# A change to a kernel

A Trainium2 kernel in raw Bass. Each change is traced through the code before it is run; then its result is given, and at the end why.

## The inputs

From the reference program:

~~~python
D_MODEL = 1024
BATCH = 1
SEQ = 256
DEPTH = 2
CTX_LEN = 256
GRID_W = 64
EPS = 1e-6
ROPE_BASE = 10000.0
Q_BLOCK = 128
MLA_HEADS = 8
MLA_Q_RANK = 384
MLA_KV_RANK = 256
MLA_NOPE = 64
MLA_ROPE = 32
MLA_V = 64
MLA_SCALE = (MLA_NOPE + MLA_ROPE) ** -0.5
GLA_HEADS = 4
GLA_DK = 64
GLA_DV = 128
GLA_GATE_RANK = 16
GLA_GATE_TAU = 16.0
GLA_CHUNK = 64
GLA_QK_W = GLA_HEADS * GLA_DK
GLA_V_W = GLA_HEADS * GLA_DV
NA_HEADS = 8
NA_HEAD_DIM = 64
NA_KH = 8
NA_KW = 16
NA_W = NA_HEADS * NA_HEAD_DIM
NA_SCALE = NA_HEAD_DIM ** -0.5
FFN_HIDDEN = ((8 * D_MODEL + 3 * 256 - 1) // (3 * 256)) * 256
N_BRANCH = 3
MLA_OUT_W = MLA_HEADS * MLA_V
A_SPLITS = (MLA_Q_RANK, MLA_KV_RANK, MLA_ROPE)
B_SPLITS = (GLA_QK_W, GLA_QK_W, GLA_V_W, GLA_V_W, GLA_GATE_RANK, GLA_GATE_RANK)
C_SPLITS = (NA_W, NA_W, NA_W)
GROUP_SPLITS = (sum(A_SPLITS), sum(B_SPLITS), sum(C_SPLITS), N_BRANCH * D_MODEL)
IN_WIDTH = sum(GROUP_SPLITS)
_first_inputs = first_inputs
HEAD_DIM = 64
WINDOW = 128
def setup_inputs(seed=0):
    out = dict(first_inputs(seed))
    for name, value in second_inputs(seed + 1).items():
        if name != "x":
            out[name + "_2"] = value
    return out
def setup_inputs(seed=0):
    import zlib
    import numpy as np
    out = dict(_drawn_inputs(seed))
    spreads = {}
    factors = {'diff_subln_g_2': 8.0, 'swa_sink_2': 8.0}
    for name, (base, spread) in spreads.items():
        noise = np.random.default_rng([zlib.crc32(name.encode()), seed]).standard_normal(out[name].shape)
        drawn = base * np.exp(spread * noise) if base else spread * noise
        out[name] = __import__('jax').numpy.asarray(drawn.astype(out[name].dtype))
    for name, factor in factors.items():
        out[name] = (out[name] * factor).astype(out[name].dtype)
    return out
~~~

## The kernel

This version passes the check below. Parts that the changes do not touch are left out, as marked.

~~~python
import math
from contextlib import ExitStack, contextmanager
import numpy as np
import concourse.bass as bass
from concourse import mybir
F32, F32R, BF16, I32 = mybir.dt.float32, mybir.dt.float32r, mybir.dt.bfloat16, mybir.dt.int32
ALU, ACT, AX = mybir.AluOpType, mybir.ActivationFunctionType, mybir.AxisListType
P = 128
D, KD = 1024, 8
S, T = 256, 512
L = 2
QR, KVR, NOPE, ROPE, HD = 384, 256, 64, 32, 64
QH = NOPE + ROPE
HEADS = 8
F, FT = 2816, 22
GRID_W, NA_KH, NA_KW = 64, 8, 16
EPS1, EPS2 = 1e-6, 1e-5
ALPHA = (2.0 * L) ** 0.25
# ... lines 19 to 82 left out
    def tick(self, label=None, by=1):
        self.count += by
        if label is not None:
            self.marks[label] = (self.count, 0, 1)
        return self.sem, by
    def mark(self, label):
        self.marks[label] = (self.count, 0, 1)
    def at(self, label, turn=None):
        if self.known is None:
            return self.sem, 1
        base, per, n = self.known[label]
        if turn is None:
            return self.sem, base + per * (n - 1)
        return self.sem, turn * per + base if per else base
def program(nc, a, out, known):
    signals = {}
    with ExitStack() as stack:
# ... lines 100 to 116 left out
        pe_done, act_done = signal("pe_done"), signal("act_done")
        dve_done, pool_done = signal("dve_done"), signal("pool_done")
# ... lines 119 to 125 left out
        panel_used = sem("panel_used")
# ... lines 127 to 131 left out
        def at(offset, name, shape, dt=F32):
            n = int(np.prod(shape[1:])) * (2 if dt == BF16 else 4)
            t = nc.alloc_sbuf_tensor_at(name, shape, dt, offset=offset)
            return t, offset + ((n + 31) // 32) * 32
        def sb(name, shape, dt=F32):
            t, place[0] = at(place[0], name, shape, dt)
            return t
# ... lines 139 to 142 left out
        xh, xl = sb("xh", [P, KD, T], F32R), sb("xl", [P, KD, T], F32R)
        par = sb("par", [P, 2 * P + 48])
        mod = sb("mod", [P, 2 * L, 48])
# ... lines 146 to 152 stand in the diff
        gln = sb("gln", [P, L, P])
        wg = sb("wg", [P, 512])
        stat = sb("stat", [P, T])
        sq = sb("sq", [P, 2, T])
        y = sb("y", [P, 12, T])
        scratch = place[0]
        y_at = scratch - 12 * T * 4
        modt, _ = at(y_at, "modt", [P, 48 * P])
        gates, _ = at(y_at - 3 * T * 4, "gates", [P, 3, T])
# ... lines 162 to 164 left out
        def col(name, k):
            return par[:, PAR[name][0] + k:PAR[name][0] + k + 1]
        psum = stack.enter_context(nc.psum_tensor("psum", [P, 8, 512], F32))
        bank = [psum[:, b, :] for b in range(8)]
# ... lines 169 to 184 left out
        ytok, _ = at(y_at + 4 * T * 4, "ytok", [P, 4, 512])
        downs, _ = at(o_att, "downs", [P, 5, T])
        rt, _ = at(y_at + 8 * T * 4, "rt", [P, S])
        st8, _ = at(y_at + 9 * T * 4, "st8", [P, 16])
# ... lines 189 to 194 left out
        ktok, _ = at(y_at + 8 * T * 4, "ktok", [P, 4, S])
# ... lines 196 to 198 left out
        expc, _ = at(y_at + 10 * T * 4, "expc", [P, 2, T])
        o_t = o
        lr, _ = at(o_t, "lr", [P, T])
# ... lines 202 to 209 left out
        nk, o = at(o, "nk", [P, 4, T])
# ... lines 211 to 216 left out
        o = scratch
        yh, o = at(o, "yh", [P, 12, T], F32R)
        mt, o = at(o, "mt", [P, 3, T])
# ... lines 220 to 226 stand in the diff
        hidh, o = at(o, "hidh", [P, 2, 2, S], F32R)
        hidl, o = at(o, "hidl", [P, 2, 2, S], F32R)
# ... lines 229 to 238 left out
        rtmp, o = at(o, "rtmp", [P, 2, S])
# ... lines 240 to 242 left out
        ytok2, _ = at(y_at + 14 * S * 4, "ytok2", [P, 2, D])
        ed, o = at(o, "ed", [P, 2, T])
        top = max(top, o)
        f2, _ = at(y_at, "f2", [P, 14, S])
# ... lines 247 to 254 stand in the diff
        def const2(name):
            o_, n = CONST[name]
# ... lines 257 to 265 left out
        def mod_panel(l, j, first):
            c0 = 256 * j + 768 * first
# ... lines 268 to 294 left out
        def ffn_panels(w_in, w_out, last=False):
# ... lines 296 to 307 left out
        base = {}
# ... lines 309 to 329 left out
        def load_panel(sp, parts, p0, per, it):
# ... lines 331 to 335 left out
            for n, ((c0, nk, width), src) in enumerate(parts):
                dst = raw[slot][:, c0:c0 + nk * width].rearrange("p (k n) -> p k n", k=nk)
                last = n == len(parts) - 1
# ... lines 339 to 343 left out
        def split_act(act, p0, per=0, it=0, turns=1):
# ... lines 345 to 349 left out
            if p0 >= 3:
                act.wait_ge(panel_used, it * per + (p0 - 2))
            act.activation(whi[slot][:, 0:size], raw[slot][:, 0:size], ACT.Copy).then_inc(hi_ready, 1)
        def split_lo(eng, sem_, cols, p0, per, it, turns):
# ... lines 354 to 358 left out
            c0, c1 = cols(sizes[p0])
            eng.tensor_tensor(wlo[slot][:, c0:c1], raw[slot][:, c0:c1], whi[slot][:, c0:c1].bitcast(F32),
                              ALU.subtract).then_inc(sem_, 1)
        def split_dve(dve, p0, per=0, it=0, turns=1):
            split_lo(dve, lo_ready, lambda n: (0, dve_cols(n)), p0, per, it, turns)
        def split_pool(pool, p0, per=0, it=0, turns=1):
            split_lo(pool, lo_ready_pool, lambda n: (dve_cols(n), n), p0, per, it, turns)
        def open_panel(pe, p0, per=0, it=0):
# ... lines 367 to 375 stand in the diff
            return last
        ENG = {"pe": pe_done, "act": act_done, "dve": dve_done, "pool": pool_done}
        def stage(eng, me, name, prev):
            for other, s_ in ENG.items():
                if prev is not None:
                    eng.wait_ge(*s_.at(("end", prev)))
        def end(me, name):
            ENG[me].mark(("end", name))
        def pe_sum(pe, tag, nk, bk, cols):
            for k in range(nk):
                pe.wait_ge(*act_done.at((tag, "sq", k)))
                pe.matmul(bank[bk][:, cols], ones[:], sq[:, k % 2, cols], start=k == 0, stop=k == nk - 1
                          ).then_inc(*pe_done.tick((tag, "sum", k)))
        def act_squares(act, tag, srcs, cols, eps_i, n_feat, bk, ready):
            for k, s_ in enumerate(srcs):
                ready(k)
                if k >= 2:
                    act.wait_ge(*pe_done.at((tag, "sum", k - 2)))
                act.activation(sq[:, k % 2, cols], s_, ACT.Square).then_inc(*act_done.tick((tag, "sq", k)))
            act.wait_ge(*pe_done.at((tag, "sum", len(srcs) - 1)))
            act.activation(stat[:, cols], bank[bk][:, cols], ACT.Sqrt, bias=eps[:, eps_i:eps_i + 1],
                           scale=1.0 / n_feat).then_inc(*act_done.tick((tag, "std")))
        def dve_rstd(dve, tag, cols):
            dve.wait_ge(*act_done.at((tag, "std")))
            dve.reciprocal(stat[:, cols], stat[:, cols]).then_inc(*dve_done.tick((tag, "rstd")))
            dve.wait_ge(*dve_done.at((tag, "rstd")))
        KINDS = ((0, slice(0, S)), (1, slice(S, T)))
# ... lines 403 to 405 left out
        def mla_items(l):
            lat = [(hd, q, 0, T) for hd in range(HEADS) for q in range(2)]
            ctx = [(hd, q, S, S) for hd in range(HEADS) for q in (2, 3)] if l < L - 1 else []
# ... lines 409 to 419 stand in the diff
                for k in range(nk):
                    c = slice(P * tok, P * tok + P)
                    pe.matmul(dst, lhs_h[:, k, c], vh(k), start=k == 0, stop=False, skip_group_check=True)
                    pe.matmul(dst, lhs_h[:, k, c], vl(k), start=False, stop=False, skip_group_check=True)
                    last = pe.matmul(dst, lhs_l[:, k, c], vh(k), start=False, stop=k == nk - 1, skip_group_check=True)
                return last
            pe.wait_ge(*pool_done.at("setup"))
# ... lines 427 to 434 left out
            for j, n in enumerate((P, 82, 48)):
# ... lines 436 to 448 stand in the diff
                        m.then_inc(*pe_done.tick((l_tag, "mm", g)))
                return g0 + len(tiles)
            def generic_t(l_tag, p, toks, g0, banks=(4, 5, 6, 7)):
                open_panel(pe, p)
                for i, t in enumerate(toks):
                    g = g0 + i
                    if g >= len(banks):
                        pe.wait_ge(*dve_done.at((l_tag, "ev", g - len(banks))))
                    m = proj_t(p, t, 8, xh, xl, bank[banks[g % len(banks)]][:, 0:256],
                               lambda w_: (lambda k: w_[:, 256 * k:256 * k + 256]))
                    if i == len(toks) - 1:
                        m.then_inc(panel_used, 1)
                    else:
                        m.then_inc(*pe_done.tick((l_tag, "mm", g)))
# ... lines 463 to 492 left out
            def turn_y(tag, toks, src, n_tiles=4, engine=None):
                for i, t in enumerate(toks):
                    for b in range(n_tiles // 4):
# ... lines 496 to 498 left out
                            pe.wait_ge(*dve_done.at((tag, "turned", g - 2)))
# ... lines 500 to 516 stand in the diff
                    pe.wait_ge(hid_hi, it * step + pair_end)
                    pe.wait_ge(hid_lo, it * step + pair_end)
                    for j in range(2):
                        for n in range(8):
                            w0 = 1024 * j + P * n
                            dst = bank[n // 2][:, S * (n % 2):S * (n % 2) + S]
                            pe.matmul(dst, hi[:, w0:w0 + P], hidh[:, s_, j, :], start=False, stop=False, skip_group_check=True)
                            pe.matmul(dst, hi[:, w0:w0 + P], hidl[:, s_, j, :], start=False, stop=False, skip_group_check=True)
                            m = pe.matmul(dst, lo[:, w0:w0 + P], hidh[:, s_, j, :], start=False, stop=False, skip_group_check=True)
                    m.then_inc(panel_used, 1)
                def body(p, per, it, t, step):
                    hidden(0, p, per, it, t, step)
                    hidden(1, p + 1, per, it, t + 1, step)
                    output(p + 2, per, it, t, step, 0)
# ... lines 531 to 537 stand in the diff
                    body(p0 + 2, 6, it, t0 + 2, 4)
                if last:
                    body(p0 + 2 + 24, 0, 0, t0 + 18, 0)
                output(p0 + 32, 0, 0, t0 + 22, 0, 0)
            site = [0]
            for l in range(L):
# ... lines 544 to 546 left out
                def mod_turn(p, per, it, taken):
                    for j in range(3):
                        hi, lo = open_panel(pe, p + j, per, it)
# ... lines 550 to 557 left out
                        m.then_inc(panel_used, 1)
                def mod_rows(tiles, part):
                    for n in tiles:
                        m = pe.transpose(bank[4][:, 2 * n:2 * n + 2], modt[0:2, P * n:P * n + P], ident[0:2, 0:2])
                    m.then_inc(*pe_done.tick(("mod", l, "turn", part)))
# ... lines 563 to 568 left out
                stage(pe, "pe", ("norm1", l), ("mod", l))
                mod_rows(range(16, 48), 1)
                pe_sum(pe, ("norm1", l), 8, 6, slice(0, T))
# ... lines 572 to 580 stand in the diff
                pe.wait_ge(*dve_done.at((tg, "ev", 5)))
                pe.matmul(bank[7][0:QH, 0:S], const("rot1", QH)[:, 0:QH], kr[0:QH, 0:S], start=True, stop=True
# ... lines 583 to 760 left out
                with repeat(pe, 8) as it:
                    hi, lo = open_panel(pe, p0, 3, it)
# ... lines 763 to 770 left out
                    gate(1024, 1, hi, lo).then_inc(panel_used, 1)
                    hi, lo = open_panel(pe, p0 + 1, 3, it)
# ... lines 773 to 775 left out
                    branch(1536, 4, 4, hi, lo).then_inc(panel_used, 1)
                    hi, lo = open_panel(pe, p0 + 2, 3, it)
                    branch(0, 5, 8, hi, lo).then_inc(panel_used, 1)
# ... lines 779 to 786 left out
                stage(pe, "pe", ("norm2", l), ("out", l))
                pe_sum(pe, ("norm2", l), 8, 6, slice(0, TM))
# ... lines 789 to 798 stand in the diff
            stage(pe, "pe", "block2", ("ffn", L - 1))
            pe_sum(pe, "final", 8, 6, slice(0, S))
# ... lines 801 to 820 stand in the diff
                            g = generic_f(tg, p0 + 6 + j, [(0, P), (P, P)], 8, 256, slice(0, S), xh, xl, g)
                        open_panel(pe, p0 + 8)
# ... lines 823 to 826 left out
                        for t in range(2):
# ... lines 828 to 830 left out
                            if t == 1:
                                m.then_inc(panel_used, 1)
# ... lines 833 to 847 left out
                        prev = tg
# ... lines 849 to 876 left out
                        for j in range(4):
                            g = generic_f(tg, base[tg] + j, [(0, P), (P, P)], 8, 256, slice(0, S), xh, xl, g)
                        layer_norm_pe(tg)
# ... lines 880 to 892 stand in the diff
                        m = pe.transpose(bank[2 * t + b][:, c * P:(c + 1) * P], h[:, 4 * b + c, P * t:P * t + P], ident)
                    m.then_inc(*pe_done.tick(("oT", 2 * t + b)))
            end("pe", "store")
        def product(eng, tag, p, i, n, g):
            if i == n - 1:
                eng.wait_ge(panel_used, p + 1)
# ... lines 899 to 901 left out
        def _(act):
            def step(p, per=0, it=0, turns=1):
                split_act(act, p + 2, per, it, turns)
            act.wait_ge(*pool_done.at("setup"))
# ... lines 906 to 914 left out
            def norm_hi(tag, nk, src, dst, parts, rdy):
                for k in range(nk):
                    act.wait_ge(*dve_done.at((tag, "t", k)))
                    for cols, bias in parts(k):
                        if bias is None:
                            m = act.activation(dst(k, cols), src(k, cols), ACT.Copy)
                        else:
                            m = act.activation(dst(k, cols), src(k, cols), ACT.Identity, bias=bias)
                    m.then_inc(*act_done.tick((tag, "hi", k)))
# ... lines 924 to 952 left out
            def ffn(tag, p0, t0, last=False):
                def hidden(c, p, per, it, t, nstep, s_, turns):
                    step(p, per, it, turns)
                    act.wait_ge(panel_used, it * per + (p + 1))
                    if t >= 2:
                        act.wait_ge(hid_done, it * nstep + (t - 1))
                    act.activation(sg[:, c, :], bank[4 + c][:, 0:S], ACT.Silu).then_inc(silu_done, 1)
                    act.wait_ge(hid_done, it * nstep + (t + 1))
                    act.activation(hidh[:, s_, c, :], hidf[:, c, :], ACT.Copy).then_inc(hid_hi, 1)
                def body(p, per, it, t, nstep, turns):
                    for half in range(2):
                        hidden(0, p + 3 * half, per, it, t + 2 * half, nstep, 1 - half, turns)
                        hidden(1, p + 1 + 3 * half, per, it, t + 1 + 2 * half, nstep, 1 - half, turns)
                        step(p + 2 + 3 * half, per, it, turns)
                hidden(0, p0, 0, 0, t0, 0, 0, 1)
                hidden(1, p0 + 1, 0, 0, t0 + 1, 0, 0, 1)
                n = 4 if last else 5
                with repeat(act, n) as it:
                    body(p0 + 2, 6, it, t0 + 2, 4, n)
                if last:
                    body(p0 + 26, 0, 0, t0 + 18, 0, 1)
                step(p0 + 32)
            site = [0]
            for l in range(L):
# ... lines 977 to 983 left out
                end("act", ("mod", l))
# ... lines 985 to 991 stand in the diff
                p0 = base["mla", l]
                stage(act, "act", tg, ("norm1", l))
                TM = mix_tokens(l)
# ... lines 995 to 997 left out
                for name, n_, c_, off, bk, dst in (("q", 3, slice(0, TM), 0, 6, qdh), ("kv", 2, slice(0, T), 3, 5, kvh)):
# ... lines 999 to 1005 left out
                    act.activation(stat[:, c_], bank[bk][:, c_], ACT.Sqrt, bias=eps[:, 0:1],
                                   scale=1.0 / (P * n_)).then_inc(*act_done.tick((t2, "std")))
                    for k in range(n_):
                        act.wait_ge(*dve_done.at((t2, "t", k)))
                        act.activation(dst[:, k, c_], downs[:, off + k, c_], ACT.Copy).then_inc(*act_done.tick((t2, "hi", k)))
# ... lines 1011 to 1097 left out
                with repeat(act, 8) as it:
                    for j in range(3):
                        step(p0 + j, 3, it, 8)
                        if j == 0:
                            act.wait_ge(panel_used, it * 3 + (p0 + 1))
                            act.wait_ge(merged, it + m0)
                            for b in range(2):
                                act.activation(gates[:, b, 0:TM], bank[b][:, 0:TM], ACT.Sigmoid).then_inc(gate_ready, 1)
                        if j == 1:
                            act.wait_ge(panel_used, it * 3 + (p0 + 2))
                            act.activation(gates[:, 2, 0:TM], bank[2][:, 0:TM], ACT.Sigmoid).then_inc(gate_ready, 1)
# ... lines 1109 to 1112 left out
                act.wait_ge(panel_used, base[tg])
                for k in range(8):
                    act.activation(xh[:, k, 0:TM], mf[:, k, 0:TM], ACT.Copy).then_inc(*act_done.tick((tg, "mh", k)))
                for j in range(4):
                    step(base[tg] + j)
                end("act", tg)
# ... lines 1119 to 1125 stand in the diff
                    tg = ("ffn", l, part)
                    stage(act, "act", tg, ("norm2", l) if part == 0 else ("ffn", l, part - 1))
                    ffn(tg, base[tg], FT * site[0])
# ... lines 1129 to 1136 left out
            act.activation(ast[:, 0:2 * L], ast[:, 0:2 * L], ACT.Exp).then_inc(*act_done.tick("lam exp"))
            act_squares(act, "final", [h[:, k, 0:S] for k in range(8)], slice(0, S), 0, D, 6, lambda k: None)
            for k in range(8):
                act.wait_ge(*dve_done.at(("final", "t", k)))
                act.activation(xh[:, k, 0:S], h[:, k, 0:S], ACT.Copy).then_inc(*act_done.tick(("final", "hi", k)))
            end("act", "block2")
# ... lines 1143 to 1150 stand in the diff
                    act.activation(xh[:, k, 0:S], h[:, k, 0:S], ACT.Identity, bias=col("ln_b_2", ln_col(tg) + k)
                                   ).then_inc(*act_done.tick((tg, "hi", k)))
            for l in range(L):
                for which in (1, 2):
                    if which == 2:
# ... lines 1156 to 1180 left out
                        for i in range(2):
                            for b in range(2):
                                g = 2 * i + b
                                act.wait_ge(*pe_done.at(((tg, "y"), "turn", g)))
                                act.activation(xh[:, 4 * b:4 * b + 4, P * i:P * i + P], bank[6 + g % 2].rearrange("p (c n) -> p c n", c=4),
                                               ACT.Copy).then_inc(*act_done.tick((tg, "turned hi", g)))
# ... lines 1187 to 1193 left out
                        prev = tg
                    tg = ("ffn%d" % which, l)
                    stage(act, "act", tg, prev)
# ... lines 1197 to 1206 stand in the diff
            stage(act, "act", "store", prev)
            end("act", "store")
        @block.vector
        def _(dve):
            def step(p, per=0, it=0, turns=1):
                split_dve(dve, p + 2, per, it, turns)
            dve.wait_ge(*pool_done.at("setup"))
            for g in range(8):
                t, half = g // 2, g % 2
# ... lines 1216 to 1229 left out
            def modulated_norm(tg, l, tile0, cols_n):
                w = "norm1_w" if tile0 == 0 else "norm2_w"
                for v in range(2):
                    m = dve.scalar_tensor_tensor(mul[:, v, :], mod[:, 2 * l + v, tile0 + 8:tile0 + 16], 1.0,
                                                 par[:, PAR[w][0] + 8 * l:PAR[w][0] + 8 * l + 8], ALU.add, ALU.mult)
# ... lines 1235 to 1252 stand in the diff
                    if n < N:
                        hook(n)
# ... lines 1255 to 1257 left out
                        if it_.get("bias") is not None:
                            c0, c1 = it_["bias_cols"]
                            dve.tensor_tensor(b[:, c0:c1], b[:, c0:c1], it_["bias"], ALU.add).then_inc(*dve_done.tick((tag, "biased", n)))
# ... lines 1261 to 1308 left out
            def ffn(tag, p0, t0, last=False):
                def hidden(c, p, per, it, t, nstep, s_, turns):
                    step(p, per, it, turns)
                    dve.wait_ge(silu_done, it * nstep + (t + 1))
                    if t >= 2:
                        dve.wait_ge(hid_hi, it * nstep + (t - 1))
                    dve.tensor_tensor(hidf[:, c, :], sg[:, c, :], bank[4 + c][:, S:2 * S], ALU.mult).then_inc(hid_done, 1)
                    dve.wait_ge(hid_hi, it * nstep + (t + 1))
                    dve.tensor_tensor(hidl[:, s_, c, :], hidf[:, c, :], hidh[:, s_, c, :].bitcast(F32), ALU.subtract).then_inc(hid_lo, 1)
                def body(p, per, it, t, nstep, turns):
                    for half in range(2):
                        hidden(0, p + 3 * half, per, it, t + 2 * half, nstep, 1 - half, turns)
                        hidden(1, p + 1 + 3 * half, per, it, t + 1 + 2 * half, nstep, 1 - half, turns)
                        step(p + 2 + 3 * half, per, it, turns)
                hidden(0, p0, 0, 0, t0, 0, 0, 1)
                hidden(1, p0 + 1, 0, 0, t0 + 1, 0, 0, 1)
                n = 4 if last else 5
                with repeat(dve, n) as it:
                    body(p0 + 2, 6, it, t0 + 2, 4, n)
                if last:
                    body(p0 + 26, 0, 0, t0 + 18, 0, 1)
                step(p0 + 32)
# ... lines 1331 to 1336 left out
            site = [0]
            for l in range(L):
                stage(dve, "dve", ("mod", l), "load" if l == 0 else ("ffn", l - 1))
                p0 = base["mod", l]
                def mod_turn(p, per, it, turns, cols):
                    for j in range(3):
                        step(p + j, per, it, turns)
                        dve.wait_ge(panel_used, it * per + (p + j + 1))
                        dve.tensor_copy(modt[0:2, cols(j)], bank[5 + j][0:2, 0:S]).then_inc(mod_taken, 1)
                def mod_bias(tiles, part):
                    dve.wait_ge(*pe_done.at(("mod", l, "turn", part)))
                    o_ = PAR["b_mod"][0] + 48 * l
                    n0, n1 = tiles[0], tiles[-1] + 1
                    turned = bank[4][:, 0:96].rearrange("p (n v) -> p v n", v=2)
                    for v in range(2):
                        m = dve.tensor_tensor(mod[:, 2 * l + v, n0:n1], turned[:, v, n0:n1], par[:, o_ + n0:o_ + n1], ALU.add)
                    m.then_inc(*dve_done.tick(("mod", l, "vectors", part)))
                    dve.wait_ge(*dve_done.at(("mod", l, "vectors", part)))
                mod_turn(p0, 0, 0, 1, lambda j: slice(S * j, S * j + S))
                with repeat(dve, 7) as it:
                    mod_turn(p0 + 3, 3, it, 7, lambda j: bass.ds(it * (3 * S) + (3 + j) * S, S))
                mod_bias(range(16), 0)
# ... lines 1359 to 1366 stand in the diff
                stage(dve, "dve", tg, ("norm1", l))
                TM = mix_tokens(l)
                OT = TM // P
# ... lines 1370 to 1614 left out
            for n in range(2):
# ... lines 1616 to 1620 left out
                for i, c_ in enumerate((P1, P2, P3)):
                    dve.scalar_tensor_tensor(ang[:, n, :], rtmp[:, 1, :], -c_, src, ALU.mult, ALU.add).then_inc(*dve_done.tick(("less", n, i)))
                    dve.wait_ge(*dve_done.at(("less", n, i)))
                    src = ang[:, n, :]
                dve.tensor_scalar(ang[:, n, :], ang[:, n, :], n * math.pi / 2, PI, ALU.add, ALU.min).then_inc(*dve_done.tick(("clip", n)))
# ... lines 1626 to 1629 left out
            for l in range(L):
                for c_ in range(2):
# ... lines 1632 to 1634 left out
                    dve.tensor_reduce(ast[:, 2 * l + c_:2 * l + c_ + 1], ltmp(l, c_), AX.X, ALU.add
                                      ).then_inc(*dve_done.tick("lam dots" if (l, c_) == (L - 1, 1) else None))
            dve.wait_ge(*act_done.at("lam exp"))
            for l in range(L):
                lambda_init = 0.8 - 0.6 * math.exp(-0.3 * l)
                dve.scalar_tensor_tensor(lam[:, l:l + 1], ast[:, 2 * l + 1:2 * l + 2], -lambda_init, ast[:, 2 * l:2 * l + 1],
# ... lines 1641 to 1653 stand in the diff
                dve.wait_ge(*act_done.at((tg, "mean")))
# ... lines 1655 to 1667 stand in the diff
                        tg = ("win2", l)
                        p0 = base[tg]
                        stage(dve, "dve", tg, prev)
# ... lines 1671 to 1713 left out
                        dve.reciprocal(ast[:, 12:20], ast[:, 12:20]).then_inc(*dve_done.tick((tg, "rstd")))
                        dve.wait_ge(*dve_done.at((tg, "rstd")))
# ... lines 1716 to 1720 left out
                        def write(i, b, src):
                            dve.wait_ge(*act_done.at((tg, "turned hi", 2 * i + b)))
                            dst = slice(4 * b, 4 * b + 4)
                            return dve.tensor_tensor(xl[:, dst, P * i:P * i + P], src, xh[:, dst, P * i:P * i + P].bitcast(F32), ALU.subtract)
                        turn_evac((tg, "y"), range(2), write, n_tiles=8)
                        end("dve", tg)
# ... lines 1727 to 1732 stand in the diff
                                g = 2 * j + i
                                product(dve, tg, base[tg] + j, i, 2, g)
                                dve.scalar_tensor_tensor(h[:, g, 0:S], h[:, g, 0:S], ALPHA, bank[4 + g % 4][:, 0:S], ALU.mult, ALU.add
# ... lines 1736 to 1739 left out
                        prev = tg
                    tg = ("ffn%d" % which, l)
                    stage(dve, "dve", tg, prev)
# ... lines 1743 to 1752 stand in the diff
            stage(dve, "dve", "store", prev)
            for g in range(4):
                dve.wait_ge(*pe_done.at(("oT", g)))
                dve.tensor_copy(ytok2[:, g // 2, 512 * (g % 2):512 * (g % 2) + 512], bank[g]).then_inc(*dve_done.tick(("stored", g)))
            end("dve", "store")
        @block.gpsimd
        def _(pool):
            def step(p, per=0, it=0, turns=1):
                split_pool(pool, p + 2, per, it, turns)
# ... lines 1762 to 1775 stand in the diff
                        step(p0 + 2 + j, 6, it, n)
                if last:
                    for j in range(6):
                        step(p0 + 26 + j)
                step(p0 + 32)
            for l in range(L):
# ... lines 1782 to 1822 left out
                for r in range(2):
                    b = nbias[64 * r:64 * r + 64].rearrange("p h s c -> p (h s) c")
                    pool.affine_select(b[:, :, 0:48], b[:, :, 0:48], pattern=[[0, 48], [1, 48]], compare_op=ALU.is_ge, fill=NEG,
                                       base=8, channel_multiplier=-1).then_inc(*pool_done.tick((tg, "low", r)))
                    pool.wait_ge(*pool_done.at((tg, "low", r)))
                    pool.affine_select(b[:, :, 16:64], b[:, :, 16:64], pattern=[[0, 48], [-1, 48]], compare_op=ALU.is_ge, fill=NEG,
                                       base=-9, channel_multiplier=1).then_inc(*pool_done.tick((tg, "bias", r)))
                    pool.wait_ge(*pool_done.at((tg, "bias", r)))
# ... lines 1831 to 1841 left out
                end("pool", ("norm2", l))
                for part in range(mix_tokens(l) // S):
                    ffn(("ffn", l, part), base["ffn", l, part])
# ... lines 1845 to 1870 stand in the diff
            def row(v):
                return v.unsqueeze(0)
# ... lines 1873 to 1955 left out
def kernel(**inputs):
# ... lines 1957 to 1966 left out
    _, known = build(None)
    nc, _ = build(known)
    return run_bass_kernel_spmd(nc, [arrays], core_ids=[0]).results[0]["out"]
~~~

## The check

Each version is built for the chip and then run in the instruction-level simulator with its race detector on. The run must end, and the outputs must be finite and agree with the reference within bounds. A version can fail by a data race, a semaphore race, a deadlock, NaN or inf, wrong values, a read of memory that it has not written, or a refusal by the build. The simulator fills memory that was never written with NaN and refuses most reads of bytes that still belong to an earlier tile.

## Change 1, to the kernel above

~~~diff
--- before.py
+++ after.py
@@ -146,7 +146,7 @@
         ch, cl = sb("ch", [P, 8, 2], F32R), sb("cl", [P, 8, 2], F32R)
         mul = sb("mul", [P, 2, 8])
         ones = sb("ones", [P, P])
-        eps = sb("eps", [P, 2])
+        eps = sb("eps", [P, 3])
         zero = sb("zero", [P, 512], BF16)
         bands = nc.dram_tensor("bias_bands", (L, 7, HEADS, GRID_W, GRID_W), F32, kind="Internal").ap()
         cst = sb("cst", [P, N_CONST1])
@@ -220,7 +220,7 @@
         mf, o = at(o, "mf", [P, KD, T])
         top = max(top, o)
         yl, _ = at(y_at, "yl", [P, 12, T], F32R)
-        h_n, _ = at(scratch, "h_n", [P, 2, T])
+        h_n, _ = at(scratch, "h_n", [P, 3, T])
         o = scratch
         hidf, o = at(o, "hidf", [P, 2, S])
         sg, o = at(o, "sg", [P, 2, S])
@@ -247,8 +247,8 @@
         assert top <= nc.sbuf_usable_end, (top, nc.sbuf_usable_end)
         def prd(j):
             return ed[:, j % 2, :]
-        def utmp(k):
-            return ed[:, k // 2 % 2, S * (k % 2):S * (k % 2) + S] if k < 4 else ytok2[:, 0, S * (k - 4):S * (k - 4) + S]
+        def ln_bank(tag):
+            return 2 if tag[0] == "out2" else 6
         def ln_col(tag):
             name, l_ = tag
             return 24 * l_ + 8 * ("ffn1", "out2", "ffn2").index(name)
@@ -367,9 +367,11 @@
             for s_ in (hi_ready, lo_ready, lo_ready_pool):
                 pe.wait_ge(s_, it * per + (p0 + 1))
             return whi[p0 % 3], wlo[p0 % 3]
-        def three(pe, dst, pairs, start=True):
+        def three(pe, dst, pairs, start=True, fresh=None):
             last = None
             for n, (sh, sl, mh, ml) in enumerate(pairs):
+                if fresh is not None:
+                    pe.wait_ge(*dve_done.at((fresh, "lo", n)))
                 pe.matmul(dst, sh, mh, start=start and n == 0, stop=False, skip_group_check=True)
                 pe.matmul(dst, sh, ml, start=False, stop=False, skip_group_check=True)
                 last = pe.matmul(dst, sl, mh, start=False, stop=n == len(pairs) - 1, skip_group_check=True)
@@ -409,11 +411,11 @@
             return sorted(lat + ctx)
         @block.tensor
         def _(pe):
-            def proj_f(p, cols, width, n0, n, nk, rhs_h, rhs_l, dst, c0=0):
+            def proj_f(p, cols, width, n0, n, nk, rhs_h, rhs_l, dst, fresh=None):
                 hi, lo = whi[p % 3], wlo[p % 3]
                 v = [t[:, 0:nk * width].rearrange("p (k n) -> p k n", k=nk)[:, :, n0:n0 + n] for t in (hi, lo)]
                 return three(pe, dst, [(v[0][:, k, :], v[1][:, k, :], rhs_h[:, k, cols], rhs_l[:, k, cols])
-                                       for k in range(nk)])
+                                       for k in range(nk)], fresh=fresh)
             def proj_t(p, tok, nk, lhs_h, lhs_l, dst, view):
                 vh, vl = view(whi[p % 3]), view(wlo[p % 3])
                 last = None
@@ -436,13 +438,14 @@
                 m = pe.transpose(bank[0][:, j * P:j * P + n], ptok[0:n, j, :], ident[0:n, 0:n])
             m.then_inc(*pe_done.tick("par"))
             end("pe", "load")
-            def generic_f(l_tag, p, tiles, nk, width, cols, rhs_h, rhs_l, g0, banks=(4, 5, 6, 7)):
+            def generic_f(l_tag, p, tiles, nk, width, cols, rhs_h, rhs_l, g0, banks=(4, 5, 6, 7), fresh=None):
                 open_panel(pe, p)
                 for i, (n0, n) in enumerate(tiles):
                     g = g0 + i
                     if g >= len(banks):
                         pe.wait_ge(*dve_done.at((l_tag, "ev", g - len(banks))))
-                    m = proj_f(p, cols, width, n0, n, nk, rhs_h, rhs_l, bank[banks[g % len(banks)]][0:n, cols])
+                    m = proj_f(p, cols, width, n0, n, nk, rhs_h, rhs_l, bank[banks[g % len(banks)]][0:n, cols],
+                               fresh=fresh if i == 0 else None)
                     if i == len(tiles) - 1:
                         m.then_inc(panel_used, 1)
                     else:
@@ -500,17 +503,18 @@
                         for c in range(4):
                             m = pe.transpose(bank[6 + g % 2][:, c * P:(c + 1) * P], src(i)[:, (4 * b + c) * P:(4 * b + c + 1) * P], ident)
                         m.then_inc(*pe_done.tick((tag, "turn", g)))
-            def ffn(tag, p0, t0, cols, last=False):
+            def ffn(tag, p0, t0, cols, last=False, fresh=None):
                 for b in range(4):
                     m = pe.matmul(bank[b], zero[:, 0:P], zero[:], start=True, stop=True)
-                def hidden(c, p, per, it, t, step):
+                def hidden(c, p, per, it, t, step, fresh=None):
                     hi, lo = open_panel(pe, p, per, it)
                     if t >= 2:
                         pe.wait_ge(hid_done, it * step + (t - 1))
                     for half in range(2):
                         v = [w_[:, 1024 * half:1024 * half + 1024].rearrange("p (k n) -> p k n", k=8) for w_ in (hi, lo)]
                         m = three(pe, bank[4 + c][:, S * half:S * half + S],
-                                  [(v[0][:, k, :], v[1][:, k, :], xh[:, k, cols], xl[:, k, cols]) for k in range(8)])
+                                  [(v[0][:, k, :], v[1][:, k, :], xh[:, k, cols], xl[:, k, cols]) for k in range(8)],
+                                  fresh=fresh if half == 0 else None)
                     m.then_inc(panel_used, 1)
                 def output(p, per, it, pair_end, step, s_):
                     hi, lo = open_panel(pe, p, per, it)
@@ -531,7 +535,7 @@
                     hidden(0, p + 3, per, it, t + 2, step)
                     hidden(1, p + 4, per, it, t + 3, step)
                     output(p + 5, per, it, t + 2, step, 1)
-                hidden(0, p0, 0, 0, t0, 0)
+                hidden(0, p0, 0, 0, t0, 0, fresh)
                 hidden(1, p0 + 1, 0, 0, t0 + 1, 0)
                 n = 4 if last else 5
                 with repeat(pe, n) as it:
@@ -572,9 +576,8 @@
                 end("pe", ("norm1", l))
                 tg = ("mla", l)
                 p0 = base["mla", l]
-                stage(pe, "pe", tg, ("norm1", l))
                 TM = mix_tokens(l)
-                g = generic_f(tg, p0, [(0, P), (P, P)], 8, 256, slice(0, TM), xh, xl, 0)
+                g = generic_f(tg, p0, [(0, P), (P, P)], 8, 256, slice(0, TM), xh, xl, 0, fresh=("norm1", l))
                 g = generic_f(tg, p0 + 1, [(0, P), (P, P)], 8, 256, slice(0, T), xh, xl, g)
                 g = generic_f(tg, p0 + 2, [(0, P)], 8, P, slice(0, TM), xh, xl, g)
                 g = generic_f(tg, p0 + 3, [(0, QH)], 8, QH, slice(0, T), xh, xl, g)
@@ -789,10 +792,9 @@
                 end("pe", ("norm2", l))
                 for part in range(TM // S):
                     tg = ("ffn", l, part)
-                    stage(pe, "pe", tg, ("norm2", l) if part == 0 else ("ffn", l, part - 1))
-                    if part == 0:
-                        pe.wait_ge(*dve_done.at((("norm2", l), "lo", 7)))
-                    ffn(tg, base[tg], FT * site[0], KINDS[part][1])
+                    if part:
+                        stage(pe, "pe", tg, ("ffn", l, part - 1))
+                    ffn(tg, base[tg], FT * site[0], KINDS[part][1], fresh=("norm2", l) if part == 0 else None)
                     site[0] += 1
                     end("pe", tg)
                 end("pe", ("ffn", l))
@@ -801,20 +803,19 @@
             end("pe", "block2")
             prev = "block2"
             def layer_norm_pe(tg):
-                pe.wait_ge(*dve_done.at((tg, "u", 7)))
                 for k in range(8):
-                    pe.matmul(bank[6][:, 0:S], ones[:], h[:, k, 0:S], start=k == 0, stop=k == 7
+                    pe.wait_ge(*dve_done.at((tg, "u", k)))
+                    pe.matmul(bank[ln_bank(tg)][:, 0:S], ones[:], h[:, k, 0:S], start=k == 0, stop=k == 7
                               ).then_inc(*pe_done.tick((tg, "mean", k)))
-                pe_sum(pe, tg, 8, 7, slice(0, S))
+                pe_sum(pe, tg, 8, ln_bank(tg) + 1, slice(0, S))
             for l in range(L):
                 for which in (1, 2):
                     if which == 2:
                         tg = ("win2", l)
                         p0 = base[tg]
-                        stage(pe, "pe", tg, prev)
                         g = 0
                         for j in range(4):
-                            g = generic_f(tg, p0 + j, [(0, P), (P, P)], 8, 256, slice(0, S), xh, xl, g)
+                            g = generic_f(tg, p0 + j, [(0, P), (P, P)], 8, 256, slice(0, S), xh, xl, g, fresh=prev if j == 0 else None)
                         for j in range(2):
                             g = generic_t(tg, p0 + 4 + j, range(2), g)
                         for j in range(2):
@@ -880,13 +881,14 @@
                         end("pe", tg)
                         prev = tg
                     tg = ("ffn%d" % which, l)
-                    stage(pe, "pe", tg, prev)
-                    ffn(tg, base[tg], FT * site[0], slice(0, S), last=which == 2 and l == L - 1)
+                    ffn(tg, base[tg], FT * site[0], slice(0, S), last=which == 2 and l == L - 1,
+                        fresh=prev if prev != "block2" else "final")
                     site[0] += 1
                     layer_norm_pe(tg)
                     end("pe", tg)
                     prev = tg
             stage(pe, "pe", "store", prev)
+            pe.wait_ge(*pool_done.at((prev, "h", 7)))
             for t in range(2):
                 for b in range(2):
                     for c in range(4):
@@ -985,7 +987,7 @@
                 tg = ("norm1", l)
                 stage(act, "act", tg, ("mod", l))
                 act_squares(act, tg, [h[:, k, :] for k in range(8)], slice(0, T), 0, D, 6, lambda k: None)
-                norm_hi(tg, 8, lambda k, c: h_n[:, k % 2, c], lambda k, c: xh[:, k, c],
+                norm_hi(tg, 8, lambda k, c: h_n[:, k % 3, c], lambda k, c: xh[:, k, c],
                         lambda k: [(c, mod[:, 2 * l + kind, k:k + 1]) for kind, c in KINDS], None)
                 end("act", tg)
                 tg = ("mla", l)
@@ -1119,7 +1121,7 @@
                 tg = ("norm2", l)
                 stage(act, "act", tg, ("out", l))
                 act_squares(act, tg, [h[:, k, 0:TM] for k in range(8)], slice(0, TM), 0, D, 6, lambda k: None)
-                norm_hi(tg, 8, lambda k, c: h_n[:, k % 2, c], lambda k, c: xh[:, k, c],
+                norm_hi(tg, 8, lambda k, c: h_n[:, k % 3, c], lambda k, c: xh[:, k, c],
                         lambda k: [(c, mod[:, 2 * l + kind, 24 + k:25 + k]) for kind, c in KINDS[:TM // S]], None)
                 end("act", tg)
                 for part in range(TM // S):
@@ -1143,8 +1145,9 @@
             prev = "block2"
             def layer_norm_act(tg):
                 act.wait_ge(*pe_done.at((tg, "mean", 7)))
-                act.activation(rtmp[:, 0, :], bank[6][:, 0:S], ACT.Copy, scale=1.0 / D).then_inc(*act_done.tick((tg, "mean")))
-                act_squares(act, tg, [h[:, k, 0:S] for k in range(8)], slice(0, S), 1, D, 7,
+                act.activation(rtmp[:, 0, :], bank[ln_bank(tg)][:, 0:S], ACT.Copy, scale=1.0 / D
+                               ).then_inc(*act_done.tick((tg, "mean")))
+                act_squares(act, tg, [h[:, k, 0:S] for k in range(8)], slice(0, S), 1 if tg[0] == "out2" else 2, D, ln_bank(tg) + 1,
                             lambda k: act.wait_ge(*dve_done.at((tg, "d", k))))
                 for k in range(8):
                     act.wait_ge(*dve_done.at((tg, "t", k)))
@@ -1197,10 +1200,6 @@
                     last = which == 2 and l == L - 1
                     ffn(tg, base[tg], FT * site[0], last)
                     site[0] += 1
-                    act.wait_ge(panel_used, base[tg] + 33)
-                    for k in range(8):
-                        act.activation(utmp(k), bank[k // 2][:, S * (k % 2):S * (k % 2) + S], ACT.Copy, scale=0.5
-                                       ).then_inc(*act_done.tick((tg, "half", k)))
                     layer_norm_act(tg)
                     end("act", tg)
                     prev = tg
@@ -1235,18 +1234,21 @@
                 m.then_inc(*dve_done.tick((tg, "mul")))
                 dve.wait_ge(*dve_done.at((tg, "mul")))
                 dve_rstd(dve, tg, slice(0, cols_n))
-                for k in range(8):
-                    if k >= 2:
-                        dve.wait_ge(*act_done.at((tg, "hi", k - 2)))
-                    for kind, c in KINDS[:cols_n // S]:
-                        m = dve.scalar_tensor_tensor(h_n[:, k % 2, c], h[:, k, c], mul[:, kind, k:k + 1], stat[:, c], ALU.mult, ALU.mult)
-                    m.then_inc(*dve_done.tick((tg, "t", k)))
-                    dve.wait_ge(*dve_done.at((tg, "t", k)))
-                    dve.wait_ge(*act_done.at((tg, "hi", k)))
-                    for kind, c in KINDS[:cols_n // S]:
-                        m = dve.scalar_tensor_tensor(xl[:, k, c], h_n[:, k % 2, c], mod[:, 2 * l + kind, tile0 + k:tile0 + k + 1],
-                                                     xh[:, k, c].bitcast(F32), ALU.add, ALU.subtract)
-                    m.then_inc(*dve_done.tick((tg, "lo", k)))
+                for k in range(9):
+                    if k < 8:
+                        if k >= 3:
+                            dve.wait_ge(*dve_done.at((tg, "lo", k - 3)))
+                        for kind, c in KINDS[:cols_n // S]:
+                            m = dve.scalar_tensor_tensor(h_n[:, k % 3, c], h[:, k, c], mul[:, kind, k:k + 1], stat[:, c],
+                                                         ALU.mult, ALU.mult)
+                        m.then_inc(*dve_done.tick((tg, "t", k)))
+                    if k:
+                        j = k - 1
+                        dve.wait_ge(*act_done.at((tg, "hi", j)))
+                        for kind, c in KINDS[:cols_n // S]:
+                            m = dve.scalar_tensor_tensor(xl[:, j, c], h_n[:, j % 3, c], mod[:, 2 * l + kind, tile0 + j:tile0 + j + 1],
+                                                         xh[:, j, c].bitcast(F32), ALU.add, ALU.subtract)
+                        m.then_inc(*dve_done.tick((tg, "lo", j)))
             def attend(tag, items, hook=lambda n: None, pre=None, pre_y=lambda j: None):
                 N = len(items)
                 for n in range(N + 2):
@@ -1359,8 +1361,8 @@
                 end("dve", ("mod", l))
                 tg = ("norm1", l)
                 stage(dve, "dve", tg, ("mod", l))
+                mod_bias(range(16, 48), 1)
                 modulated_norm(tg, l, 0, T)
-                mod_bias(range(16, 48), 1)
                 end("dve", tg)
                 tg = ("mla", l)
                 p0 = base["mla", l]
@@ -1641,13 +1643,14 @@
                                          ALU.add, ALU.subtract)
                 dve.tensor_scalar(subln[:, l, :], subln[:, l, :], 1.0 - lambda_init, None, ALU.mult).then_inc(*dve_done.tick(("lam", l)))
             dve_rstd(dve, "final", slice(0, S))
-            for k in range(8):
-                dve.scalar_tensor_tensor(h[:, k, 0:S], h[:, k, 0:S], col("final_norm_w", k), stat[:, 0:S], ALU.mult, ALU.mult
-                                         ).then_inc(*dve_done.tick(("final", "t", k)))
-            for k in range(8):
-                dve.wait_ge(*act_done.at(("final", "hi", k)))
-                dve.tensor_tensor(xl[:, k, 0:S], h[:, k, 0:S], xh[:, k, 0:S].bitcast(F32), ALU.subtract
-                                  ).then_inc(*dve_done.tick(("final", "lo", k)))
+            for k in range(9):
+                if k < 8:
+                    dve.scalar_tensor_tensor(h[:, k, 0:S], h[:, k, 0:S], col("final_norm_w", k), stat[:, 0:S], ALU.mult, ALU.mult
+                                             ).then_inc(*dve_done.tick(("final", "t", k)))
+                if k:
+                    dve.wait_ge(*act_done.at(("final", "hi", k - 1)))
+                    dve.tensor_tensor(xl[:, k - 1, 0:S], h[:, k - 1, 0:S], xh[:, k - 1, 0:S].bitcast(F32), ALU.subtract
+                                      ).then_inc(*dve_done.tick(("final", "lo", k - 1)))
             end("dve", "block2")
             prev = "block2"
             def layer_norm_dve(tg):
@@ -1655,13 +1658,15 @@
                 for k in range(8):
                     dve.tensor_tensor(h[:, k, 0:S], h[:, k, 0:S], rtmp[:, 0, :], ALU.subtract).then_inc(*dve_done.tick((tg, "d", k)))
                 dve_rstd(dve, tg, slice(0, S))
-                for k in range(8):
-                    dve.scalar_tensor_tensor(h[:, k, 0:S], h[:, k, 0:S], col("ln_g_2", ln_col(tg) + k), stat[:, 0:S], ALU.mult, ALU.mult
-                                             ).then_inc(*dve_done.tick((tg, "t", k)))
-                for k in range(8):
-                    dve.wait_ge(*act_done.at((tg, "hi", k)))
-                    dve.scalar_tensor_tensor(xl[:, k, 0:S], h[:, k, 0:S], col("ln_b_2", ln_col(tg) + k), xh[:, k, 0:S].bitcast(F32),
-                                             ALU.add, ALU.subtract).then_inc(*dve_done.tick((tg, "lo", k)))
+                for k in range(9):
+                    if k < 8:
+                        dve.scalar_tensor_tensor(h[:, k, 0:S], h[:, k, 0:S], col("ln_g_2", ln_col(tg) + k), stat[:, 0:S], ALU.mult, ALU.mult
+                                                 ).then_inc(*dve_done.tick((tg, "t", k)))
+                    if k:
+                        j = k - 1
+                        dve.wait_ge(*act_done.at((tg, "hi", j)))
+                        dve.scalar_tensor_tensor(xl[:, j, 0:S], h[:, j, 0:S], col("ln_b_2", ln_col(tg) + j), xh[:, j, 0:S].bitcast(F32),
+                                                 ALU.add, ALU.subtract).then_inc(*dve_done.tick((tg, "lo", j)))
             for l in range(L):
                 for which in (1, 2):
                     if which == 2:
@@ -1727,6 +1732,7 @@
                         tg = ("out2", l)
                         stage(dve, "dve", tg, ("att2", l))
                         dve_done.mark((tg, "ml"))
+                        dve.wait_ge(*pool_done.at((("ffn1", l), "h", 7)))
                         for j in range(4):
                             step(base[tg] + j)
                             for i in range(2):
@@ -1743,10 +1749,12 @@
                     last = which == 2 and l == L - 1
                     ffn(tg, base[tg], FT * site[0], last)
                     site[0] += 1
+                    dve.wait_ge(panel_used, base[tg] + 33)
+                    if prev != "block2":
+                        dve.wait_ge(*pool_done.at((prev, "h", 7)))
                     for k in range(8):
-                        dve.wait_ge(*act_done.at((tg, "half", k)))
-                        dve.scalar_tensor_tensor(h[:, k, 0:S], h[:, k, 0:S], ALPHA, utmp(k), ALU.mult, ALU.add
-                                                 ).then_inc(*dve_done.tick((tg, "u", k)))
+                        dve.scalar_tensor_tensor(h[:, k, 0:S], h[:, k, 0:S], 2 * ALPHA, bank[k // 2][:, S * (k % 2):S * (k % 2) + S],
+                                                 ALU.mult, ALU.add).then_inc(*dve_done.tick((tg, "u", k)))
                     layer_norm_dve(tg)
                     end("dve", tg)
                     prev = tg
@@ -1762,14 +1770,22 @@
             pool.memset(ones[:], 1.0)
             pool.memset(eps[:, 0:1], EPS1)
             pool.memset(eps[:, 1:2], EPS2)
+            pool.memset(eps[:, 2:3], 4 * EPS2)
             pool.memset(wg[:], 0.0)
             pool.memset(zero[:], 0.0).then_inc(*pool_done.tick("setup"))
             end("pool", "load")
             split_pool(pool, 0)
             split_pool(pool, 1)
-            def ffn(tag, p0, last=False):
+            def layer_norm_pool(tg):
+                for k in range(8):
+                    pool.wait_ge(*dve_done.at((tg, "lo", k)))
+                    pool.tensor_scalar(h[:, k, 0:S], h[:, k, 0:S], col("ln_b_2", ln_col(tg) + k), None, ALU.add
+                                       ).then_inc(*pool_done.tick((tg, "h", k)))
+            def ffn(tag, p0, last=False, norm=None):
                 for j in range(2):
                     step(p0 + j)
+                if norm is not None:
+                    layer_norm_pool(norm)
                 n = 4 if last else 5
                 with repeat(pool, n) as it:
                     for j in range(6):
@@ -1845,26 +1861,25 @@
                     end("pool", ("ffn", l, part))
                 end("pool", ("ffn", l))
             end("pool", "block2")
-            def layer_norm_pool(tg):
-                for k in range(8):
-                    pool.wait_ge(*dve_done.at((tg, "lo", k)))
-                    pool.tensor_scalar(h[:, k, 0:S], h[:, k, 0:S], col("ln_b_2", ln_col(tg) + k), None, ALU.add
-                                       ).then_inc(*pool_done.tick((tg, "h", k)))
+            prev = None
             for l in range(L):
                 for which in (1, 2):
                     if which == 2:
                         for j in range(9):
                             step(base["win2", l] + j)
+                            if j == 1:
+                                layer_norm_pool(prev)
                         end("pool", ("win2", l))
                         end("pool", ("att2", l))
                         for j in range(4):
                             step(base["out2", l] + j)
-                        layer_norm_pool(("out2", l))
                         end("pool", ("out2", l))
+                        prev = ("out2", l)
                     tg = ("ffn%d" % which, l)
-                    ffn(tg, base[tg], last=which == 2 and l == L - 1)
-                    layer_norm_pool(tg)
+                    ffn(tg, base[tg], last=which == 2 and l == L - 1, norm=prev)
                     end("pool", tg)
+                    prev = tg
+            layer_norm_pool(prev)
             end("pool", "store")
         @block.sync
         def _(sp):
~~~

### Trace

1. Hunks in order.
- `eps` goes to 3 columns; `h_n` goes to 3 slots of T at `scratch`.
- `utmp` is dropped; `ln_bank(tag)` gives 2 for "out2", otherwise 6.
- `three`, `proj_f`, `generic_f`, PE `ffn`: a `fresh` tag waits on DVE `(fresh, "lo", n)` per contraction tile.
- PE loses `stage` for `mla`, `ffn` part 0, `win2` and `ffn1`/`ffn2`.
- `layer_norm_pe`: wait per "u" k; banks `ln_bank` and `ln_bank + 1`.
- PE "store" waits on Pool `(prev, "h", 7)`.
- Act: `k % 3`, new banks, eps column 1 or 2; the "half" copies are dropped.
- DVE: `modulated_norm` is skewed by one; `mod_bias(range(16, 48), 1)` comes earlier; "final" and layer norm are skewed; `u` is now `2 * ALPHA * h + bank`; new waits on Pool "h".
- Pool: sets `eps[:, 2:3]`; the bias add on h moves into the next site.

2. `eps`: the row grows from 8 to 12 bytes, still padded to 32 by `at`, so nothing shifts. Column 2 is written by `pool.memset(eps[:, 2:3], 4 * EPS2)` before the "setup" tick that Act waits on. Closed.

3. Arithmetic. Before, u = ALPHA·h + 0.5·bank; now it is twice that. Mean and d double, and the variance is 4 times as large. Sqrt(4·var + 4·EPS2) is twice the old standard deviation, so the ratio is unchanged. "out2" never had the 0.5 and keeps eps column 1. Values agree.

4. `h_n` rotation. DVE trips: k=0 writes slot 0. k=1 writes slot 1, then waits hi 0 and writes lo 0. k=3 waits lo 0 and rewrites slot 0; hi 0 was waited on before lo 0. k=7 waits lo 4 for slot 1. k=8 does only lo 7, reading slot 1. Is t j complete before lo j reads it? Act's hi j waits on `(tag, "t", k)`, and lo j waits on hi j. Closed by `dve.wait_ge(*act_done.at((tg, "hi", j)))`.

5. `h_n` is now 6144 bytes from `scratch`. `hidf` takes 0..2048, `sg` 2048..4096, `hidh` from 4096, so slot 2 covers part of `hidh`. Who writes `hidh` first? Act, in `ffn`, after `stage(act, "act", tg, ("norm2", l) ...)`, which still waits for DVE's end of norm2. Closed.

6. PE without `stage` at `mla`. The first tile waits lo 0..7, which orders xh through hi. Bank 4 also held the `mod_rows` transposes; its reader `mod_bias(range(16, 48), 1)` now precedes `modulated_norm` on DVE and is waited on there, so lo 0 implies it is done. That move closes bank 4. Bank 6 holds the norm sum; Act's Sqrt precedes DVE's rstd and hence every lo. The third tile, which enters bank 6, follows all lo waits. Closed.

7. PE `ffn` part 0. Its opening zero matmuls touch banks 0 to 3 with no wait. Just before them is `pe_sum` into bank 6, and before that the norm2 stage on all engines' ends of ("out", l). Banks 0 to 3 are therefore free. Hidden tiles enter bank 4 after lo 0. Closed.

8. "final" to `ffn1` of layer 0. `stage(pe, "pe", "block2", ("ffn", L - 1))` covers the earlier readers of banks 0 to 3, and "final" sums in bank 6. The visible DVE and Act block2 lines touch no other bank. Hidden tiles wait `("final", "lo", n)`, which are ticked 0..7. Closed.

9. `layer_norm_pe` for an ffn. DVE `u` k reads bank k // 2, that is 0..3, while PE sums into bank 6 after u 0. Different banks. Then `pe_sum` into bank 7 needs sq k, which needs d k, which needs Act's mean copy of bank 6. Next site `win2`: bank 4 after lo 0, banks 6 and 7 after all lo. Next site `ffn1` of layer 1: banks 0..3 are zeroed after u 7, so all DVE reads of them are complete. Closed.

10. `layer_norm_pe` for ("out2", l). `ln_bank` is 2, so the mean goes to bank 2 and the square sums to bank 3. Banks 4 to 7 are read by DVE's `bank[4 + g % 4]`, which makes 2 and 3 safe against that stream. The PE lines that open "out2" are left out, so earlier use of banks 2 and 3 is not judged.

11. What follows on PE after that? `layer_norm_pe(tg)`, `end("pe", tg)`, `prev = tg`, `tg = ("ffn%d" % which, l)`, then `ffn(...)`. `end` is only a mark. The deleted line is `stage(pe, "pe", tg, prev)`. `ffn` begins
`for b in range(4): m = pe.matmul(bank[b], zero[:, 0:P], zero[:], start=True, stop=True)`,
ahead of `open_panel` and of any `fresh` wait. So which reads of banks 2 and 3 can still be open?

12. Bank 2: Act's `act.activation(rtmp[:, 0, :], bank[ln_bank(tg)][:, 0:S], ACT.Copy, ...)` ticks "mean"; DVE's d 0 waits for it; sq 0 waits for d 0; PE's first square sum waits for sq 0. The bank 2 read is therefore finished before PE leaves the norm. Closed.

13. Bank 3: PE waits `(tag, "sq", 7)`, issues the last sum into `bank[3][:, 0:256]` and ticks `("out2", "sum", 7)`. Act then does `act.wait_ge(*pe_done.at((tag, "sum", len(srcs) - 1)))` and reads `bank[3][:, 0:256]` in the Sqrt, ticking "std". PE waits on nothing that follows "std" before its zero matmul for b = 3: the last PE wait on Act is sq 7, which precedes the Sqrt in Act's queue. The matmul writes 512 columns of bank 3 on all partitions, the bytes the Sqrt reads. The first wait that would imply "std" is `(("out2", l), "lo", 0)` inside `hidden`, after all four zero matmuls. Nothing orders the pair. The Trainium skill's PSUM page states that a TensorE write and a ScalarE read in one bank and quadrant at once are not arbitrated and raise a collision error. The zero write may even land first, giving sqrt(eps). Both layers reach this at `ffn2`.

14. Pool's late bias add. Pool waits lo k before rewriting h tile k; lo k waited on hi k, so both readers of that tile are done. DVE's next write of h waits `(prev, "h", 7)` in ffn, or `(("ffn1", l), "h", 7)` in out2. Could Pool's two steps before the add block it? Panel p0+3 can need at most panel p0 of the same site, and PE reaches that on lo alone. No cycle. "store" waits the final h 7. Closed.

15. DVE's `panel_used` at base + 33: the site has panels p0..p0+32, and the last output increments to base + 33. Closed.

16. Weighing: banks, slots, values and Pool ordering hold except for bank 3 between "out2" and `ffn2`. There the removed PE stage was the wait that held the zeroing behind Act's Sqrt, and the printed code from the norm through the zero matmuls has no substitute. The unordered pair exists on every schedule, and the race detector should report it at layer 0. The forecast is a data race on PSUM bank 3, ahead of any wrong value.

Verdict before the run: it fails with a data race (chance of passing: 4 in 100).

### Result

The version failed with a data race.

~~~text
PsumBankConflict: PSUM bank conflict (core 0): Activation READ(psum) and the earlier PE WRITE(psum) both use PSUM bank 3, partitions 0-31, and nothing orders them: the earlier instruction is PE instruction #14067 and engine Activation is only synchronized with PE instructions through #14063.
Prior Instruction I-8907 :  PE Matmult out=[dt.float32@psum_set+1536:[[4096, 128], [1, 512]]] in=[dt.bfloat16@zero_68_set:[[512, 128], [1, 512]], dt.bfloat16@zero_68_set:[[512, 128], [1, 128]]] start_tensor_calc=True stop_tensor_calc=True tile_size=(128, 128) tile_position=(0, 0) 
Current Instruction I-14051 : ACT Activation wait:S[pe_done]>=689 out=[dt.float32@stat_72_set:[[512, 128], [1, 256]]] in=[dt.float32@psum_set+1536:[[4096, 128], [1, 256]], dt.float32@eps_67_set+1:[[3, 128], [1, 1]], 0.0009765625, 0] func=ActivationFunctionType.Sqrt  update:S[act_done]++1
~~~

## Trying a fix

Step 13 found it: the current instruction I-14051 is Act's Sqrt of ("out2", 0) reading bank 3, and I-8907 (PE #14067) is the b = 3 zero matmul opening `ffn2`. PE needs a wait for Act's "std" tick before that zeroing.

~~~diff
--- before.py
+++ after.py
@@ -882,4 +882,6 @@
                         prev = tg
                     tg = ("ffn%d" % which, l)
+                    if which == 2:
+                        pe.wait_ge(*act_done.at((prev, "std")))
                     ffn(tg, base[tg], FT * site[0], slice(0, S), last=which == 2 and l == L - 1,
                         fresh=prev if prev != "block2" else "final")
~~~

At both `ffn2` sites `prev` is ("out2", l), so the wait puts the zero matmuls behind the Sqrt's completion. That Sqrt needs only sum 7, already issued by PE, so no cycle arises. At the `ffn1` sites the norm uses banks 6 and 7, or "final" uses 6, so none is added. The remaining risk is a later hidden conflict, in banks or in SBUF, at a left-out line. Chance of passing: 85 in 100.

The patched version passed the check.

The pass confirms that a wait for the Sqrt's "std" tick before the zeroing closes the conflict on bank 3; the patched version was not run on a chip. The patch cures the fault and keeps the change. It orders slightly more than needed: banks 0 to 2 wait too, so their zeroing no longer overlaps the Sqrt. A wait before the b = 3 matmul alone would serve. Layer 0 is inferred from program order, not named by the message.

## Why change 1 failed

The Trainium skill's PSUM page gives the rule: a TensorE write and a ScalarE read of one bank and quadrant must be ordered. Before the change, PE's `stage(pe, "pe", tg, prev)` waited for Act's end of `out2`, and the norm used banks 6 and 7, which the zeroing does not touch. On a chip, coinciding accesses mostly give the reader wrong data. No chip run is shown.

The trace in hindsight. Step 13 decided it, naming the bank, the write and the read that the message then reported. Steps 11 and 12 had isolated the missing wait and cleared bank 2. Step 10 left earlier use of banks 2 and 3 unjudged because the opening PE lines of `out2` are left out, and step 8 spoke of visible lines. The pass settles both doubts for the check, because the patched version adds its wait at `ffn2` and leaves the opening of `out2` and the zeroing after "final" as they were. It also bears out the closings on `h_n`, the doubled scale and Pool's late bias add, which the patch does not touch. That both layers reach the pair follows from the code, not from the message.

To carry over. When a whole-stage wait is replaced by waits at the first operand use, list every instruction that now runs before those waits, such as a matmul that zeroes PSUM banks. For each bank and quadrant it writes, find the wait or chain of waits that orders it after the last earlier read or write by each other engine, especially where the same change moves a sum into that bank.
